# A change to a kernel

A Trainium2 kernel in raw Bass. Each change is traced through the code before it is run; then its result is given, and at the end why.

## The inputs

From the reference program:

~~~python
D_MODEL = 1024
BATCH = 1
SEQ = 512
DEPTH = 2
CHUNK = 64
N_MIXERS = 2
N_A_LAYERS = (DEPTH + 1) // 2
N_B_LAYERS = DEPTH // 2
SGU_CHUNK = 2 * CHUNK
SGU_HALF = D_MODEL
SGU_GROUPS = 16
SGU_GROUP_DIM = SGU_HALF // SGU_GROUPS
RWKV_HEAD_DIM = 64
RWKV_HEADS = D_MODEL // RWKV_HEAD_DIM
DECAY_LORA = 64
AAA_LORA = 64
GATE_LORA = 160
GN_EPS = 64e-5
N_SHIFT_MIX = 6
FFN_DIM = 2816
CONV_WIDTH = 3
RMS_EPS = 1e-6
GRID_W = 64
NORM_EPS = 1e-6
NA_HEADS = 8
NA_HEAD_DIM = 64
NA_WIDTH = NA_HEADS * NA_HEAD_DIM
NA_KH_MAX = 8
NA_KW = 16
SSD_D_INNER = D_MODEL
SSD_HEAD_DIM = 64
SSD_HEADS = SSD_D_INNER // SSD_HEAD_DIM
SSD_GROUPS = 4
SSD_STATE = 128
SSD_CONV = 4
SSD_CHUNK = 128
SSD_CONV_DIM = SSD_D_INNER + 2 * SSD_GROUPS * SSD_STATE
DT_MIN = 0.001
DT_MAX = 0.1
EVEN_SPLITS = [NA_WIDTH, 2 * NA_WIDTH, 3 * NA_WIDTH,
               3 * NA_WIDTH + SSD_D_INNER,
               3 * NA_WIDTH + SSD_D_INNER + SSD_CONV_DIM]
EVEN_MIX_WIDTH = NA_WIDTH + SSD_D_INNER
def setup_inputs(seed=0):
    out = dict(first_inputs(seed))
    for name, value in second_inputs(seed + 1).items():
        if name != "x":
            out[name + "_2"] = value
    return out
def setup_inputs(seed=0):
    import zlib
    import numpy as np
    out = dict(_drawn_inputs(seed))
    spreads = {}
    factors = {'sgu_g_v': 3.076,
     'rwkv_w1': 8.0,
     'rwkv_w2': 8.0,
     'rwkv_a1': 8.0,
     'rwkv_a2': 8.0,
     'rwkv_ln_b': 4.823,
     'na_q_norm_2': 8.0,
     'na_k_norm_2': 8.0,
     'na_rel_bias_2': 8.0,
     'ssd_conv_b_2': 5.096,
     'ssd_D_2': 7.26,
     'ssd_out_norm_2': 3.558,
     'odd_mix_norm_2': 8.0,
     'gqa_q_norm_2': 8.0,
     'gqa_k_norm_2': 8.0,
     'ffn_norm_2': 3.324}
    for name, (base, spread) in spreads.items():
        noise = np.random.default_rng([zlib.crc32(name.encode()), seed]).standard_normal(out[name].shape)
        drawn = base * np.exp(spread * noise) if base else spread * noise
        out[name] = __import__('jax').numpy.asarray(drawn.astype(out[name].dtype))
    for name, factor in factors.items():
        out[name] = (out[name] * factor).astype(out[name].dtype)
    return out
~~~

## The kernel

This version passes the check below. Parts that the changes do not touch are left out, as marked.

~~~python
from contextlib import ExitStack, contextmanager
import numpy as np
import concourse.bass as bass
from concourse import mybir
F32 = mybir.dt.float32
F32R = mybir.dt.float32r
ACT = mybir.ActivationFunctionType
ALU = mybir.AluOpType
AX = mybir.AxisListType.X
P = 128
T = 512
D = 1024
# ... lines 13 to 25 left out
CONST_PARTS = [("ident", P), ("le", P), ("lt", P), ("ge", P), ("block_low", P),
               ("ones", P), ("rot", P), ("window", HD), ("head_rows", HD), ("head_strips", 3 * P), ("centred", 2 * P), ("eps", 2)]
VECTOR_PARTS = [("mix_g", 16), ("ffn_g", 16), ("final_g", 8), ("sgu_b", 16), ("sgu_gv", 8), ("sgu_bs", 16),
                ("mu", 48), ("a0", 8), ("k_k", 8), ("k_a", 8), ("ln_b", 8),
                ("conv_w", 264), ("conv_b", 88), ("even_g", 8), ("ssd_cw", 64), ("ssd_cb", 16),
                ("ssd_D", 16), ("ssd_g", 8), ("dt_bias", 32), ("A_log", 32), ("na_qk", 8), ("odd_g", 8), ("even_in_g", 8),
# ... lines 32 to 40 left out
def build(nc, dram, out):
    with ExitStack() as whole:
# ... lines 43 to 47 left out
        arena = sbuf("arena", [P, 64, T])
# ... lines 49 to 58 left out
        rows = sbuf("rows", [P, 4, T])
# ... lines 60 to 66 left out
        psum = whole.enter_context(nc.psum_tensor("psum", [P, 8, T], F32))
# ... lines 68 to 108 left out
        def con(name, width=P, off=0, rows_=P):
            a = CONST_AT[name] + off
            return const[0:rows_, a:a + width]
        def col(name, i=0, n=1, rows_=slice(0, P)):
            a = VECTOR_AT[name] + i
            if isinstance(i, int):
                return vec[rows_, a:a + n]
            return vec[rows_, bass.ds(a, n)]
# ... lines 117 to 214 left out
        def products(pe, name, rhs, taken, ready=None, bank_free=None, after_first=None, after_unit=None, bank_of=None):
            st = Stream(name)
            def body(g):
                for r in range(st.body):
# ... lines 219 to 236 left out
                        nc.tensor.matmul(psum[:, m, :], high_r[:, r % HIGHS, blk], x_low,
                                         start=False, stop=False)
                        mm = nc.tensor.matmul(psum[:, m, :], ring_low[:, r % R, blk], x_high,
                                              start=False, stop=end)
                    mm.then_inc(unit_done, 1)
                    if first and r == 0 and after_first:
                        after_first()
# ... lines 244 to 249 stand in the diff
            turn = g * (16 * st.body // R) + 16 * ((st.first + r) // R + 1)
            act.wait_ge(slot_filled[r % R], turn)
            wait(act, unit_done, n + (1 - HIGHS))
            nc.scalar.activation(high_r[:, r % HIGHS, 0:nk * P], ring[:, r % R, 0:nk * P], ACT.Copy).then_inc(unit_high, 1)
        def split_low(dve, st, g, r, ops=nc.vector):
            nk = st.place(r % st.body)[2]
            dve.wait_ge(unit_high, g * st.body + (st.first + r + 1))
# ... lines 257 to 345 left out
        def norm(src, dst, n, sums_of, gain, scale, guard, guard_op, parts=None, squares_ready=False):
            with phase("squared", "summed", "guarded", "rooted", "inverted", "spread_done", "scaled", "high_done",
# ... lines 348 to 365 left out
                def _(pe):
                    for i in range(sums):
# ... lines 368 to 372 left out
                        else:
                            t = order[i]
                            nc.tensor.matmul(psum[strip(sums_of.strip_of(t)), 4, :], sums_of.gather(t), work[:, i % 4, :],
                                             start=sums_of.first(t), stop=sums_of.last(t, n)).then_inc(summed, 1)
                    pe.wait_ge(inverted, 1)
                    for i in range(0 if one else n):
                        if i >= 4:
                            pe.wait_ge(scaled, i - 3)
                        nc.tensor.matmul(psum[:, i % 4, :], sums_of.spread(i), rows[strip(sums_of.strip_of(i)), 0, :],
# ... lines 382 to 411 left out
        def strip(q):
            return slice(q * 32, (q + 1) * 32)
        class Heads:
            def order(n):
                return range(n)
            def strip_of(i):
                return i % 4
# ... lines 419 to 424 left out
            def spread(i):
                at = CONST_AT["head_strips"] + i // 4 * P
                return const[strip(i % 4), at:at + P]
        class Groups:
            def order(n):
                return [*range(0, n, 2), *range(1, n, 2)]
            def strip_of(i):
                return i // 2
# ... lines 433 to 438 left out
            def spread(i):
                at = CONST_AT["ident"] + i // 2 * 32
                return const[strip(i // 2), at:at + 1].to_broadcast([32, P])
        def transposes(n, src, read, engines=("scalar", "vector")):
            with phase("turned", "read_act", "read_dve") as (block, turned, read_act, read_dve):
# ... lines 444 to 447 left out
                def _(pe):
                    for j in range(n):
                        if j >= 8:
                            pe.wait_ge(sem[who[j - 8]], upto_[j - 8])
                        for b in range(4):
                            tr = nc.tensor.transpose(psum[:, j % 8, b * P:(b + 1) * P], src(j, b), con("ident"))
# ... lines 454 to 469 left out
        def by_chunk(bank):
            return bank.rearrange("p (c f) -> p c f", c=NCH)
        def to_tokens(src_tile, n, dst):
            transposes(n, lambda j, b: src_tile(j)[:, b * P:(b + 1) * P],
                       lambda eng, j, bank: copy_on(eng, dst[:, :, j * P:(j + 1) * P], by_chunk(bank)))
# ... lines 475 to 485 left out
        class ToEven(Handed):
            def __init__(self):
                super().__init__(XH, XL, lambda i: col("even_in_g", i))
            def squares(self, act, i, m, totalled, gain_squared, gain_used):
# ... lines 490 to 493 left out
                nc.scalar.activation(square_sum[:, :] if first else arena[:, ZS + m % 2, :], tile_of(resid, i), ACT.Square,
                                     scale=col("final_g", i)).then_inc(gain_squared, 1)
# ... lines 496 to 510 left out
        def feed_forward(layer, out_name, out_rhs, out_inputs, out_ready=None, out_bank_free=None):
            up, down = f"up{layer}", f"down{layer}"
            conv, last = layer < 2, layer == 3
            gain = (lambda i: col("ffn_g", i + layer * KD)) if conv else (lambda i: col("ffn2_g", i + (layer - 2) * KD))
# ... lines 515 to 523 left out
            onward = to_even or (Handed(XH, XL, lambda i: col("odd_g", i)) if layer == 2 else None)
            with phase("gain_ready", "gain_squared", "gain_used", "out_taken", "out_squared", "out_summed", "totalled", "guarded", "rooted", "inverted", "scaled", "biased",
# ... lines 526 to 587 left out
                def _(dve):
                    if to_even:
                        nc.vector.tensor_tensor(col("even_in_g", 0, KD), col("final_g", 0, KD), col("even_g", 0, KD),
# ... lines 591 to 629 left out
        def sgu():
# ... lines 631 to 633 left out
            handed = Handed(XI, XR, lambda i: col("mix_g", i))
# ... lines 635 to 645 left out
            with phase(*(f"x_loaded{i}" for i in range(KD)), "vec_loaded", "const_loaded", "ws_loaded", "squared", "added", "totalled",
# ... lines 647 to 675 left out
                def _(pe):
                    def turn_v(j):
# ... lines 678 to 680 left out
                        for c in range(NCH):
                            tr = nc.tensor.transpose(psum[:, 5 + j % 2, c * P:(c + 1) * P], arena[:, VG + j % 2, c * P:(c + 1) * P], con("ident"))
# ... lines 683 to 694 left out
                    def turn_y(j):
# ... lines 696 to 700 left out
                        for c in range(NCH):
                            tr = nc.tensor.transpose(psum[:, 4 + j % 4, c * P:(c + 1) * P], mtv[:, c, j * P:(j + 1) * P], con("ident"))
# ... lines 703 to 749 left out
                def _(act):
                    def gelu(n):
# ... lines 752 to 754 left out
                        nc.scalar.activation(home(n), zs(n), ACT.Gelu, bias=col("sgu_b", n + KD if n < KD else n - KD)).then_inc(taken, 1)
                        if n < KD:
# ... lines 757 to 759 left out
                            nc.scalar.activation(arena[:, VG + n % 2, :], home(n), ACT.Copy, scale=col("sgu_gv", n)).then_inc(gained, 1)
# ... lines 761 to 765 left out
                    def keep_mixed(pair):
                        for g in (2 * pair, 2 * pair + 1):
                            act.wait_ge(mixed, 2 * pair + 2)
                            nc.scalar.activation(mtv[:, :, g * HD:(g + 1) * HD],
                                                 psum[:, 4 + pair % 4, g % 2 * 256:g % 2 * 256 + 256].rearrange("p (c f) -> p c f", c=NCH),
                                                 ACT.Identity, bias=col("sgu_bs", g)).then_inc(kept_act, 1)
# ... lines 772 to 815 left out
                def _(dve):
# ... lines 817 to 821 left out
                    def keep_mixed(pair):
                        for g in (2 * pair, 2 * pair + 1):
                            dve.wait_ge(mixed, 2 * pair + 2)
                            nc.vector.tensor_scalar(mtv[:, :, g * HD:(g + 1) * HD],
                                                    psum[:, 4 + pair % 4, g % 2 * 256:g % 2 * 256 + 256].rearrange("p (c f) -> p c f", c=NCH),
                                                    col("sgu_bs", g), None, ALU.add).then_inc(kept_dve, 1)
# ... lines 828 to 886 left out
        def rwkv():
# ... lines 888 to 989 left out
            def mix(which, i, to):
                return nc.vector.scalar_tensor_tensor(out=to, in0=tile(XX + i), scalar=col("mu", i + which * KD), in1=tile(XN + i),
                                                      op0=ALU.mult, op1=ALU.add)
            with phase("lw1_loaded", "w2_loaded", "a2_loaded", "ones_row",
# ... lines 994 to 1017 left out
                def _(sp):
                    sp.dma_start(span(AA, 5)[:, 0:8 * 288], dram["lora1"]).then_inc(lw1_loaded, 16)
                    sp.dma_start(w2[0:HD + 1, :], dram["lora_w2"]).then_inc(w2_loaded, 16)
                    sp.dma_start(a2[HD:P, :], dram["lora_a2"]).then_inc(a2_loaded, 16)
                    for name in ("rwkv_k", "rwkv_r", "rwkv_v"):
                        load_stream(sp, name)
                    sp.wait_ge(y_done, 8)
                    sp.wait_ge(spread_out, 8 * BLOCKS)
                    sp.dma_start(work[:, 0:3, :], dram["rwkv_post"]).then_inc(post_loaded, 16)
# ... lines 1027 to 1035 stand in the diff
                                         stop=Heads.last(i, KD)).then_inc(gathered, 1)
                    def low_rank(n):
                        if n == 0:
                            pe.wait_ge(lw1_loaded, 16)
                            pe.wait_ge(inverted, 1)
                        pe.wait_ge(low_rank_mixed, 3 * n + 3)
                        for at, m, to, x in ((0, 64, psum[0:HD, 4, :], 0), (64, 64, psum[HD:P, 4, :], 1),
# ... lines 1043 to 1071 left out
                    def spread_and_sum(i):
# ... lines 1073 to 1082 left out
                        nc.tensor.matmul(psum[:, 4 + i % 2, :], Heads.spread(i), inverse[strip(i % 4), 0, :], start=True, stop=True).then_inc(spread_done, 1)
# ... lines 1084 to 1165 left out
                             lambda m: pe.wait_ge(k_taken, 5 + m), after_unit=with_r)
                    token_products("rwkv_v", two_parts(VV, XN))
                    def values(u, j, n=1):
                        c, _, i0 = place(u)
                        f = (2 * i0 + j) * HD
                        return vt[:, c, f:f + n * HD]
                    def carry(u, heads_of_four=range(4)):
# ... lines 1173 to 1178 stand in the diff
                                pe.wait_ge(carried_kept, u)
                        for j in heads_of_four:
                            mm = nc.tensor.matmul(psum[:, 4, j * P:(j + 1) * P], kept(u, N)[:, j, :], solved[u % 2][:, j, :],
                                                  start=True, stop=True)
                        if heads_of_four[-1] == 3:
                            mm.then_inc(carried_done, 1)
                    def corrections_in(u):
# ... lines 1186 to 1191 left out
                        if c:
                            pe.wait_ge(s_kept, 2 * changes_before(u - 1))
                        for j in range(4):
                            if c and j % 2 == 0:
                                nc.tensor.matmul(psum[:, 5, j * HD:(j + 2) * HD], whole_w(i0 + j // 2)[:, cs],
                                                 state[:, i0 + j // 2, :], start=True, stop=False)
                            mm = nc.tensor.matmul(psum[:, 5, j * HD:(j + 1) * HD], kept(u, AK)[:, j, :],
# ... lines 1199 to 1204 stand in the diff
                                ps = slice(g * HD, (g + 1) * HD)
                                mm = nc.tensor.matmul(psum[ps, 5, (4 + j) * HD:(5 + j) * HD], solved[u % 2][ps, j, ps],
                                                      z[ps, j * HD:(j + 1) * HD], start=True, stop=True)
                        mm.then_inc(first_done, 1)
                    def round_of(u, n):
                        if n:
                            pe.wait_ge(round_kept, 3 * u + n)
# ... lines 1212 to 1219 left out
                    def turn_keys(u):
# ... lines 1221 to 1227 left out
                        for w, slot in enumerate((AA, KK)):
                            for i in range(2):
                                tr = nc.tensor.transpose(psum[:, 6, (2 * w + i) * P:(2 * w + i + 1) * P],
                                                         arena[:, slot + i0 + i, cs], con("ident"))
# ... lines 1232 to 1240 left out
                    def turn_bonus(h):
                        for b in range(2):
                            nc.tensor.transpose(psum[:, 7, HALF + b * P:HALF + (b + 1) * P],
                                                bonus_rows[:, h * HALF + b * P:h * HALF + (b + 1) * P], con("ident"))
# ... lines 1245 to 1249 left out
                            pe.wait_ge(g2_kept, n - 3)
                        nc.tensor.matmul(psum[:, n % 4, :], g2[:, n * P:(n + 1) * P], hidden_g, start=True, stop=False)
                    def gate_rest(m):
                        pe.wait_ge(rest_spread, 3)
                        for n in range(m, m + 4):
                            q = slice(n % 4 * 32, n % 4 * 32 + 32)
                            nc.tensor.matmul(psum[:, n % 4, :], g2_rest[q, n // 4 * P:(n // 4 + 1) * P], rows[q, 3, :],
# ... lines 1257 to 1262 stand in the diff
                        if i == 4:
                            pe.wait_ge(applied, 4)
                            pe.wait_ge(last_applied, 1)
                        if i >= 4:
                            pe.wait_ge(gated, i - 3)
                        for c in range(NCH):
                            tr = nc.tensor.transpose(psum[:, 4 + i % 4, c * P:(c + 1) * P], yt[:, c, i * P:(i + 1) * P], con("ident"))
# ... lines 1270 to 1341 left out
                def _(act):
# ... lines 1343 to 1359 left out
                    def after_k(g, m, done):
# ... lines 1361 to 1368 left out
                        nc.scalar.activation(inverse[:, n % 2, :], tile(KK + n), ACT.Square, scale=col("k_k", n)).then_inc(squared, 1)
# ... lines 1370 to 1376 left out
                    def after_r(g, m, done):
# ... lines 1378 to 1380 left out
                        if n < 2:
                            for j in range(4 * n, 4 * n + 4):
# ... lines 1383 to 1386 left out
                                nc.scalar.activation(tile(AA + j), psum[:, 6 + j % 2, :], ACT.Sigmoid, bias=col("a0", j)).then_inc(a_kept, 1)
# ... lines 1388 to 1423 left out
                    def spread(u):
                        if u >= 2:
                            act.wait_ge(first_done, u - 1)
                        if u % 8 == 0:
                            act.wait_ge(turned_back, u // 8 + 1)
                        if u < 2:
                            act.wait_ge(cleared, 2 * u + 1)
                        for b in range(BLOCKS):
                            nc.scalar.activation(solved[u % 2][quarter(b), :, quarter(b)],
                                                 diagonal[u // 8][quarter(b), 4 * (u % 8):4 * (u % 8) + 4, :],
                                                 ACT.Copy).then_inc(spread_out, 1)
                    def after_v(g, m, done):
# ... lines 1436 to 1441 left out
                        elif n == 7:
                            spread(0)
# ... lines 1444 to 1493 left out
                    for u in range(UNITS):
                        if u + 1 < UNITS:
                            spread(u + 1)
# ... lines 1497 to 1521 left out
                def _(dve):
                    nc.vector.tensor_scalar(own_share, col("mu", 2 * KD, KD), -1.0, 1.0, ALU.mult, ALU.add).then_inc(share_ready, 1)
                    dve.wait_ge(inverted, 1)
                    def k_mix(i):
                        dve.wait_ge(k_shared, i + 1)
                        nc.vector.scalar_tensor_tensor(out=tile(VV + i)[:, 1:T], in0=tile(XN + i)[:, 0:T - 1],
                                                       scalar=col("mu", 2 * KD + i), in1=psum[:, 5 + i % 3, 1:T],
                                                       op0=ALU.mult, op1=ALU.add).then_inc(k_mixed, 1)
                    for i in range(KD):
                        nc.vector.scalar_tensor_tensor(out=tile(XN + i), in0=resid[:, i, :], scalar=col("mix_g", 8 + i), in1=psum[:, 4, :],
# ... lines 1532 to 1548 left out
                    def hats(i):
# ... lines 1550 to 1552 left out
                        nc.vector.scalar_tensor_tensor(out=kk, in0=k, scalar=col("k_k", i), in1=psum[:, 4 + i % 2, :],
# ... lines 1554 to 1562 left out
                        nc.vector.scalar_tensor_tensor(out=k, in0=shrink_before, scalar=col("k_a", i), in1=k,
# ... lines 1564 to 1582 left out
                    def mask(u, n):
# ... lines 1584 to 1589 left out
                        bank = score_bank(u, n // 2)
                        by = con("block_low") if kind == N else con("lt") if kind == AK else con("le")
                        at = n % 2 * 2 * P
                        nc.vector.tensor_tensor(kept(u, kind).rearrange("p (i e) t -> p e i t", e=2),
                                                psum[:, bank:bank + 2, at:at + 2 * P].rearrange("p e (i t) -> p e i t", t=P),
# ... lines 1595 to 1656 left out
                    def gate_output(i):
                        dve.wait_ge(y_turned, i + 1)
                        dve.wait_ge(g2_kept, i + 1)
                        nc.vector.scalar_tensor_tensor(out=tile(RR + i), in0=psum[:, 4 + i % 4, :], scalar=col("ln_b", i), in1=tile(KK + i),
# ... lines 1661 to 1778 left out
                         lambda pe: lambda k: pe.wait_ge(o_low_first, k + 1) if k < 4 else pe.wait_ge(o_low_last, k - 3),
                         lambda pe: lambda m: pe.wait_ge(g2_kept, 5 + m))
        def load_bias(sp, h):
            w = WINDOWS[h % 4].rearrange("p (d k) -> p d k", k=64)
            for rr in range(2):
                sp.dma_start(w[rr * 64:(rr + 1) * 64, :, :],
# ... lines 1785 to 1790 stand in the diff
            st = Stream(name)
            x_parts = two_parts(XH, XL)
            cw, cb = VECTOR_AT["ssd_cw"], VECTOR_AT["ssd_cb"]
            dt_raw, dt_rows = arena[:, 62, 0:KD * 32], arena[0:32, 62, :]
            dt_high, dt_low = (rounded(63, 1)[:, 0, a * 256:(a + 1) * 256] for a in range(2))
            xt = span(XT, 8).rearrange("p (c f) -> p c f", c=NCH)
# ... lines 1797 to 1807 left out
            def home(n):
                return arena[:, Q + n if n < CONV else XS + n - CONV if n < VALUES else V + n - VALUES if n < GATES else Z + n - GATES, :]
# ... lines 1810 to 1849 left out
            normed_tile = [rows[:, 1, :], inverse[:, 1, :]]
            (cleared_before, dt_loaded, dt_high_done, dt_low_done, totalled, guarded, rooted, inverted, first_inverted,
             scaled, biased, tap0, tap1, tap3, dt_done, dt_scaled) = even_early
            with phase("silu_done", "normed", "dt_turned", "dt_kept", "abs_done", "exp_done", "ln_done", "gains_done", "dt_ready",
                       "rate_ready", "summed", "sums_kept", "doubled", "picked", "rest", "into_done", "out_of_done", "turned", "parts_high", "parts_low",
                       "xs_turned", "xs_kept", "squared", "gathered", "qk_guarded", "qk_rooted", "qk_inverted", "qk_spread", "qk_done",
                       "spread_done", "argued", "expd", "weighted", "dtx_done", "source_done", "inside_done", "y_kept",
                       "bc_done", "bc_kept", "b_turned", "b_kept", "state_done", "first_kept", "tanh_done", "state_kept",
                       "brought", "brought_scaled", "half_added", "added",
                       "v_turned", "v_kept", "na_scored", "na_biased", "na_maxed", "na_negated", "na_expd", "na_inverted", "na_normed", "na_turned",
                       "na_turned_kept", "pv_done", "out_high", "out_low", "bias_ready",
                       "y_turned", "gated", "gate_squared", "gate_gathered", "gate_low_pool", "gate_rooted", "gate_inverted",
                       "gate_spread", "gate_normed", "gate_high", "gate_low") as \
                    (block, silu_done, normed, dt_turned, dt_kept, abs_done, exp_done, ln_done, gains_done, dt_ready,
                     rate_ready, summed, sums_kept, doubled, picked, rest, into_done, out_of_done, turned, parts_high, parts_low,
                     xs_turned, xs_kept, squared, gathered, qk_guarded, qk_rooted, qk_inverted, qk_spread, qk_done,
                     spread_done, argued, expd, weighted, dtx_done, source_done, inside_done, y_kept,
                     bc_done, bc_kept, b_turned, b_kept, state_done, first_kept, tanh_done, state_kept,
                     brought, brought_scaled, half_added, added,
                     v_turned, v_kept, na_scored, na_biased, na_maxed, na_negated, na_expd, na_inverted, na_normed, na_turned,
                     na_turned_kept, pv_done, out_high, out_low, bias_ready,
                     y_turned, gated, gate_squared, gate_gathered, gate_low_pool, gate_rooted, gate_inverted,
                     gate_spread, gate_normed, gate_high, gate_low):
# ... lines 1873 to 1901 left out
                later = []
                @block.tensor
                def _(pe):
# ... lines 1905 to 1923 left out
                    def turn_rates():
                        pe.wait_ge(dt_scaled, 1)
                        for c in range(NCH):
                            tr = nc.tensor.transpose(psum[:, 6, c * 32:(c + 1) * 32], dt_rows[:, c * CH:(c + 1) * CH], con("ident", 32, 0, 32))
# ... lines 1928 to 1935 left out
                    def turn_sums():
                        pe.wait_ge(doubled, 2)
                        for c in range(NCH):
                            tr = nc.tensor.transpose(psum[0:64, 6, c * P:(c + 1) * P],
                                                     rows[:, 1, 128 + c * 64:192 + c * 64], con("ident"))
                        tr.then_inc(turned, 1)
                    def turn_xs(j):
# ... lines 1943 to 1947 left out
                        for c in range(NCH):
                            tr = nc.tensor.transpose(psum[:, 4 + j % 2, c * P:(c + 1) * P], arena[:, XS + j, c * P:(c + 1) * P], con("ident"))
                        tr.then_inc(xs_turned, 1)
                    def gather(i):
                        pe.wait_ge(squared, i + 1)
                        if i == 0:
                            pe.wait_ge(dt_scaled, 1)
                        nc.tensor.matmul(psum[strip(i % 4), 7, :], Heads.gather(i), work[:, i % 4, :], start=Heads.first(i),
# ... lines 1956 to 1961 stand in the diff
                            pe.wait_ge(qk_done, i - 1)
                        nc.tensor.matmul(psum[:, 6 + i % 2, :], Heads.spread(i), rows[strip(i % 4), 0, :], start=True, stop=True).then_inc(qk_spread, 1)
                    def spread(u):
                        if u < 2:
                            pe.wait_ge(scaled, 21 + u)
                        else:
                            pe.wait_ge(argued, 4 * (u - 1))
                        d = u // 2 + 16 * (u % 2)
                        nc.tensor.matmul(psum[:, u % 2, :], pick[:, d:d + 1].to_broadcast([P, P]), sum_parts[:, :],
                                         start=True, stop=True).then_inc(spread_done, 1)
                    def products_bc(grp):
# ... lines 1973 to 1977 left out
                        for i in range(NCH):
                            s = slice(i * P, (i + 1) * P)
                            mm = nc.tensor.matmul(psum[:, 4, s], arena[:, BT + grp, s], arena[:, CT + grp, s], start=True, stop=True)
                        mm.then_inc(bc_done, 1)
                        for i in range(NCH):
                            s = slice(i * P, (i + 1) * P)
                            tr = nc.tensor.transpose(psum[:, 5, s], arena[:, BT + grp, s], con("ident"))
# ... lines 1985 to 1990 stand in the diff
                            pe.wait_ge(scaled, VALUES)
                        if h >= 2 and not back:
                            pe.wait_ge(y_kept, h - 1)
                        for i in range(NCH):
                            mm = nc.tensor.matmul(psum[:, 2 + h % 2, i * HD:(i + 1) * HD], work[:, u % 4, i * P:(i + 1) * P],
                                                  dtx(u)[:, i, :], start=(back == 0 and i == 0), stop=(back == 1 and i == NCH - 1))
                        mm.then_inc(inside_done, 1)
                    def states(grp, which):
                        if 0 in which:
                            pe.wait_ge(source_done, 8 * (grp + 1))
                            pe.wait_ge(b_kept, grp + 1)
                            pe.wait_ge(bc_kept, 2 * (grp + 1))
                        for k in which:
# ... lines 2004 to 2022 left out
                    def scan_unit(u):
# ... lines 2024 to 2029 left out
                        if u + 3 < UNITS:
                            spread(u + 3)
# ... lines 2032 to 2038 left out
                    def turn_values(j):
                        if j == 0:
                            pe.wait_ge(y_kept, HEADS)
                        if j >= 2:
                            pe.wait_ge(v_kept, j - 1)
                        pe.wait_ge(scaled, VALUES + j + 1)
                        for c in range(NCH):
                            tr = nc.tensor.transpose(psum[:, 2 + j % 2, c * P:(c + 1) * P], arena[:, V + j, c * P:(c + 1) * P], con("ident"))
                        tr.then_inc(v_turned, 1)
# ... lines 2048 to 2053 stand in the diff
                                                      arena[half(e), K + j, :], start=True, stop=True)
                            mm.then_inc(na_scored, 1)
                        if i in (9, 13):
# ... lines 2057 to 2067 stand in the diff
                                                             pr[u % 4][:, e, b * P:(b + 1) * P], con("ident"))
                            tr.then_inc(na_turned, 1)
                        if i >= 4 and (i % 4 or i == 4):
                            weigh_values(i - 4)
                    def weigh_values(u):
                        j, qt = divmod(u, 4)
                        pe.wait_ge(na_turned_kept, u + 1)
# ... lines 2075 to 2081 left out
                    def turn_y(j):
                        if j == 0:
                            pe.wait_ge(added, HEADS)
                        else:
                            pe.wait_ge(gated, j)
                        for c in range(NCH):
                            tr = nc.tensor.transpose(psum[:, 5, c * P:(c + 1) * P], xt[:, c, j * P:(j + 1) * P], con("ident"))
                        tr.then_inc(y_turned, 1)
                    def gather_gated(j):
# ... lines 2091 to 2109 stand in the diff
                        if n == 2:
                            turn_rates()
                        if n == 5:
                            sums()
                        if n == 7:
                            turn_sums()
                        if n in (8, 11):
# ... lines 2117 to 2123 left out
                        if n == VALUES - 2:
                            spread(0)
                            spread(1)
                        if n == VALUES - 1:
                            products_bc(0)
                            spread(2)
# ... lines 2130 to 2139 left out
                        if n >= GATES:
                            for k, i in enumerate(steps_behind(n)):
                                if n % 2 == 0 and n > GATES:
                                    turn_y(n - GATES - 2 + k)
                                step(i)
                            if n == GATES:
                                bring(15)
# ... lines 2147 to 2152 stand in the diff
                            turn_y(i - 9)
                        step(i)
                        if i == 16:
# ... lines 2156 to 2163 stand in the diff
                        act.wait_ge(dt_loaded, 16)
                        nc.scalar.activation(dt_high, dt_raw, ACT.Copy).then_inc(dt_high_done, 1)
                        act.wait_ge(guarded, 2)
                        nc.scalar.activation(work[:, 0, :], inverse[:, 0, :], ACT.Sqrt, scale=1.0 / D).then_inc(rooted, 1)
                        nc.scalar.activation(work[:, 1, :], inverse[:, 1, :], ACT.Sqrt).then_inc(rooted, 1)
                    def read(g, m, done):
                        n = g * R + m
# ... lines 2171 to 2175 left out
                        if n > GATES and n % 2:
                            for z in (n - 1, n):
# ... lines 2178 to 2182 left out
                                nc.scalar.activation(normed_tile[z % 2], home(z), ACT.Tanh, scale=0.5).then_inc(tanh_done, 1)
# ... lines 2184 to 2250 left out
                    def gate_divisors():
# ... lines 2252 to 2254 left out
                        nc.scalar.activation(rows[:, 0, :], rows[:, 0, :], ACT.Exp, scale=-0.5).then_inc(gate_inverted, 1)
                    def gated_high(i):
                        act.wait_ge(gate_normed, i + 1)
                        nc.scalar.activation(rounded(XT)[:, i, :], normed_tile[i % 2], ACT.Copy).then_inc(gate_high, 1)
                    def square_gated(j):
# ... lines 2260 to 2262 left out
                        nc.scalar.activation(square[j % 2], arena[:, Z + j, :], ACT.Square).then_inc(gate_squared, 1)
                    def beside(n):
                        if n == 1:
                            act.wait_ge(cleared_before, 1)
                        if n == 3:
# ... lines 2268 to 2271 left out
                            nc.scalar.activation(small[:, 0:32], col("A_log", 0, 32), ACT.Exp).then_inc(gains_done, 1)
# ... lines 2273 to 2329 left out
                def _(dve):
# ... lines 2331 to 2397 left out
                    def keep(h):
                        dve.wait_ge(inside_done, 2 * h + 2)
                        y = xt[:, :, h * HD:(h + 1) * HD]
                        nc.vector.scalar_tensor_tensor(out=y, in0=y, scalar=col("ssd_D", h),
                                                       in1=psum[:, 2 + h % 2, 0:4 * HD].rearrange("p (c f) -> p c f", c=NCH),
                                                       op0=ALU.mult, op1=ALU.add).then_inc(y_kept, 1)
                    def scan_unit(u):
# ... lines 2405 to 2407 left out
                        nc.vector.tensor_tensor(work[:, u % 4, :], work[:, u % 4, :], masked(u // 8, u % 2), ALU.mult).then_inc(weighted, 1)
# ... lines 2409 to 2427 left out
                    def step(i):
# ... lines 2429 to 2445 left out
                        if 1 <= i < STEPS + 1:
                            u = i - 1
                            dve.wait_ge(na_expd, 2 * (u + 1))
                            if u >= 8:
                                dve.wait_ge(na_normed, 2 * (u - 7))
                            nc.vector.reciprocal(two(rc, u), two(sm, u)).then_inc(na_inverted, 1)
                    def low(i):
                        if i % 2:
                            return
# ... lines 2455 to 2465 stand in the diff
                        x = arena[:, Z + j, :]
                        nc.vector.scalar_tensor_tensor(out=x, in0=normed_tile[j % 2], scalar=1.0, in1=x, op0=ALU.add, op1=ALU.mult).then_inc(silu_done, 1)
                        dve.wait_ge(y_turned, j + 1)
                        dve.wait_ge(silu_done, 16 + j + 1)
                        nc.vector.tensor_tensor(arena[:, Z + j, :], psum[:, 5, :], arena[:, Z + j, :], ALU.mult).then_inc(gated, 1)
                    def beside(n):
                        if n == 0:
# ... lines 2473 to 2478 left out
                        if n == 3:
                            dve.wait_ge(dt_turned, 1)
                            nc.vector.tensor_tensor(by_dt(U), by_dt(psum[:, 6, 0:128]), col("dt_bias", 0, 32).unsqueeze(1).to_broadcast([P, NCH, 32]),
# ... lines 2482 to 2490 left out
                        if n == 6:
# ... lines 2492 to 2495 left out
                            nc.vector.tensor_tensor(pick[:, :], con("ident", 32), con("ident", 32, 32), ALU.add).then_inc(picked, 1)
# ... lines 2497 to 2502 left out
                        if 2 <= n < 10:
# ... lines 2504 to 2506 left out
                            nc.vector.scalar_tensor_tensor(out=x, in0=x, scalar=col("final_g", n - 2), in1=inverse[:, 1, :],
# ... lines 2508 to 2514 left out
                        if n in (15, 17, 19, 21):
                            for i in (n - 15, n - 14):
                                x = arena[:, Q + i, :]
                                dve.wait_ge(qk_spread, i + 1)
                                nc.vector.scalar_tensor_tensor(out=x, in0=x, scalar=col("na_qk", i), in1=psum[:, 6 + i % 2, :],
# ... lines 2520 to 2549 left out
                def _(pool):
# ... lines 2551 to 2572 left out
                    for h in range(HEADS):
                        for u in (2 * h, 2 * h + 1):
                            if u >= 8:
                                pool.wait_ge(inside_done, u - 7)
                            nc.gpsimd.tensor_tensor(dtx(u), head_of(h), tiles_of(DT, h + 16 * (u % 2)).to_broadcast([P, NCH, HD]),
                                                    ALU.mult).then_inc(dtx_done, 1)
                        for u in (2 * h, 2 * h + 1):
                            pool.wait_ge(dtx_done, 2 * h + 2)
# ... lines 2581 to 2592 left out
                    for i in range(STEPS):
                        if i % 2 and i // 4 + 1 < PAIRS:
                            window(2 * (i // 4 + 1) + i % 4 // 2)
                        pool.wait_ge(na_inverted, i + 1)
                        for e in range(2):
                            x = pr[i % 4][:, e, :]
                            nc.gpsimd.tensor_scalar(x, x, one(rc, i, e), None, ALU.mult).then_inc(na_normed, 1)
                    for i in range(1, KD, 2):
                        pool.wait_ge(gate_high, i + 1)
                        nc.gpsimd.tensor_tensor(rounded(Z)[:, i, :], normed_tile[1], rounded(XT)[:, i, :].bitcast(F32),
# ... lines 2603 to 2610 stand in the diff
                        pe.wait_ge(gate_low_pool if k % 2 else gate_low, (k - 2) // 2)
                return ready
            feed_forward(2, "even_out", lambda k: two_parts(K, Q, 4)(k) if k < 4 else two_parts(XT, Z)(k - 4), None, even_out_ready)
        def gqa():
            Q, K, V, COS, SIN, VT, OUT = 8, 16, 18, 20, 21, 22, 0
            TILES, VALUES, name, after = 12, 10, "qkv", "odd_out"
            st = Stream(name)
# ... lines 2618 to 2643 left out
            with phase("rope_loaded", "squared", "gathered", "head_rooted", "head_inverted", "head_spread", "head_scaled", "rotated",
# ... lines 2645 to 2662 left out
                def _(pe):
# ... lines 2664 to 2667 left out
                    def gather(s):
# ... lines 2669 to 2674 left out
                        nc.tensor.matmul(psum[strip(i % 4), 4, :], Heads.gather(i), work[:, s % 4, :], start=Heads.first(i),
                                         stop=Heads.last(i, count)).then_inc(gathered, 1)
                    def spread(s):
                        part, i, _ = in_part(s)
                        pe.wait_ge(head_inverted, part + 1)
                        if 3 <= s <= FIRST:
                            pe.wait_ge(sin_done, s - 2 if s < FIRST else FIRST)
                        elif s > FIRST:
                            pe.wait_ge(sin_done, s)
                        nc.tensor.matmul(psum[:, turn_bank(s), :], Heads.spread(i), rows[strip(i % 4), part, :],
                                         start=True, stop=True).then_inc(head_spread, 1)
# ... lines 2686 to 2688 left out
                    def turn_values(j):
                        pe.wait_ge(scaled, scaled_before + VALUES + j + 1)
                        pe.wait_ge(sin_done, 4 + j)
                        for c in range(NCH):
                            tr = nc.tensor.transpose(psum[:, 5 + j, c * P:(c + 1) * P], arena[:, V + j, c * P:(c + 1) * P], con("ident"))
                        tr.then_inc(v_turned, 1)
                    def beside(n):
# ... lines 2696 to 2701 left out
                        if n in (8, 10):
                            for s in range(3 * (n - 8) // 2, 3 * (n - 8) // 2 + 3):
                                spread(s)
# ... lines 2705 to 2707 left out
                    def step(i):
# ... lines 2709 to 2723 left out
                        if 3 <= i < STEPS + 3:
# ... lines 2725 to 2732 left out
                            for e in range(2):
                                for b in range(4):
                                    tr = nc.tensor.transpose(psum[:, 4 + e, b * P:(b + 1) * P],
                                                             pr[u % 4][:, e, b * P:(b + 1) * P], con("ident"))
# ... lines 2737 to 2744 left out
                            for b in range(4):
                                for e in range(2):
                                    mm = nc.tensor.matmul(psum[half(e), 6, qt * P:(qt + 1) * P], vt[:, b, value_cols(j, e)],
                                                          pt[u % 2][:, e, b * P:(b + 1) * P], start=(b == 0), stop=(b == 3))
                            mm.then_inc(pv_done, 1)
                        if 1 <= i <= 8:
                            if i % 2:
# ... lines 2752 to 2757 stand in the diff
                @block.scalar
                def _(act):
                    def square(s):
                        act.wait_ge(scaled, scaled_before + s + 1)
                        if s >= 4:
                            act.wait_ge(gathered, s - 3)
                        nc.scalar.activation(work[:, s % 4, :], home(s), ACT.Square).then_inc(squared, 1)
# ... lines 2765 to 2822 left out
                def _(dve):
# ... lines 2824 to 2828 left out
                    def head_scale(s):
                        dve.wait_ge(head_spread, s + 1)
                        x = home(s)
                        nc.vector.scalar_tensor_tensor(out=x, in0=x, scalar=col("gqa_qk", s + 8 if s < 2 else s - 2), in1=psum[:, turn_bank(s), :],
# ... lines 2833 to 2923 left out
def constants():
# ... lines 2925 to 2940 left out
    parts = dict(ident=np.eye(P), le=p <= f, lt=p < f, ge=p >= f, block_low=p // BLOCK > f // BLOCK,
# ... lines 2942 to 2953 left out
def layouts(a):
# ... lines 2955 to 3004 left out
    spread = lambda v: np.broadcast_to(v, (P, v.size))
    twice = lambda v: np.concatenate([v, v])[:, None]
    vectors = dict(
# ... lines 3008 to 3014 left out
        ssd_D=spread(a["ssd_D_2"][0]), ssd_g=cols(a["ssd_out_norm_2"]),
        dt_bias=spread(a["ssd_dt_bias_2"].reshape(-1)), A_log=spread(a["ssd_A_log_2"].reshape(-1)),
# ... lines 3017 to 3033 left out
~~~

## The check

Each version is built for the chip and then run in the instruction-level simulator with its race detector on. The run must end, and the outputs must be finite and agree with the reference within bounds. A version can fail by a data race, a semaphore race, a deadlock, NaN or inf, wrong values, a read of memory that it has not written, or a refusal by the build. The simulator fills memory that was never written with NaN and refuses most reads of bytes that still belong to an earlier tile.

## Change 1, to the kernel above

~~~diff
--- before.py
+++ after.py
@@ -244,6 +244,9 @@
                     if after_unit:
                         after_unit(g * st.body + r)
             loop(pe, st.groups, body, st.unrolled)
+        def occupy(bank, n):
+            for _ in range(n):
+                nc.tensor.matmul(psum[:, bank, 0:2 * P], con("ident"), con("ident", 2 * P), start=True, stop=True)
         def split_high(act, st, g, r):
             nk = st.place(r % st.body)[2]
             n = g * st.body + (st.first + r)
@@ -1027,9 +1030,11 @@
                     sp.dma_start(rows[:, 0:2, :], dram["lora_g2"]).then_inc(g2_loaded, 16)
                 @block.tensor
                 def _(pe):
+                    occupy(6, 4)
                     nc.tensor.matmul(psum[:, 4, :], con("ones"), square_sum[:, :], start=True, stop=False)
                     pe.wait_ge(last_squared, 1)
                     nc.tensor.matmul(psum[:, 4, :], con("ones"), inverse[:, 1, :], start=False, stop=True).then_inc(totalled, 1)
+                    occupy(6, 13)
                     def gather(i):
                         pe.wait_ge(squared, i + 1)
                         nc.tensor.matmul(psum[strip(i % 4), 7, :], Heads.gather(i), inverse[:, i % 2, :], start=Heads.first(i),
@@ -1173,6 +1178,7 @@
                         if heads_of_four[0] == 0:
                             if u == 0:
                                 pe.wait_ge(diagonal_kept, 8 * BLOCKS)
+                                occupy(6, 5)
                             pe.wait_ge(masked, 4 * u + 1 if u else 2)
                             pe.wait_ge(spread_out, BLOCKS * (u + 1))
                             if u:
@@ -1199,6 +1205,8 @@
                                                   values(u, j), start=(c == 0), stop=(c == 0 or j % 2 == 1))
                         mm.then_inc(z_done, 1)
                     def solve_blocks(u):
+                        if u == 0:
+                            occupy(6, 2)
                         pe.wait_ge(z_kept, u + 1)
                         for j in range(4):
                             for g in range(2):
@@ -1257,6 +1265,7 @@
                                              start=False, stop=True).then_inc(g2_done, 1)
                     def turn_output(i):
                         if i == 0:
+                            occupy(4, 4)
                             pe.wait_ge(applied, 1)
                         if i == 3:
                             pe.wait_ge(y_kept, UNITS)
@@ -1785,6 +1794,7 @@
                              dram["na_bias"][h, 1 - rr:15 - rr, :, :].rearrange("d c k -> c d k")).then_inc(bias_loaded, 16)
         WINDOWS = [span(36 + 2 * i, 2)[:, 0:14 * 64] for i in range(4)]
         def even():
+            GATE_BANKS = (5, 7, 6, 5)
             Q, K, V, Z, XS, BT, CT, XT, VT = 8, 12, 16, 20, 28, 36, 40, 0, 60
             CONV, VALUES, GATES, TILES = 8, 24, 28, 36
             name = "even_in"
@@ -1956,6 +1966,7 @@
                                          stop=Heads.last(i, KD)).then_inc(gathered, 1)
                     def spread_qk(i):
                         if i == 0:
+                            occupy(7, 2)
                             pe.wait_ge(qk_inverted, 1)
                             pe.wait_ge(parts_low, 1)
                         if i >= 2:
@@ -1985,6 +1996,8 @@
                         tr.then_inc(b_turned, 1)
                     def inside(u):
                         h, back = u // 2, u % 2
+                        if u % 8 in (0, 6):
+                            occupy(7, 2)
                         pe.wait_ge(dtx_done, u + 1)
                         pe.wait_ge(weighted, u + 1)
                         if u == 0:
@@ -2048,6 +2061,8 @@
                     def step(i):
                         if i < STEPS:
                             j, qt = divmod(i, 4)
+                            if i == 2:
+                                occupy(5, 3)
                             wait(pe, na_biased, 2 * i)
                             for e in range(2):
                                 mm = nc.tensor.matmul(psum[:, e, :], arena[half(e), Q + j, qt * P:(qt + 1) * P],
@@ -2057,11 +2072,13 @@
                             weigh_values(i - 5)
                         if 3 <= i < STEPS + 3:
                             u = i - 3
-                            pe.wait_ge(na_normed, 2 * u + 2)
                             if u:
                                 pe.wait_ge(na_turned_kept, u)
                             else:
                                 pe.wait_ge(v_kept, PAIRS)
+                            if i in (6, 10, 14):
+                                occupy(2, 5)
+                            pe.wait_ge(na_normed, 2 * u + 2)
                             for e in range(2):
                                 for b in range(4):
                                     tr = nc.tensor.transpose(psum[:, 2 + e, b * P:(b + 1) * P],
@@ -2091,19 +2108,20 @@
                         pe.wait_ge(gate_squared, j + 1)
                         nc.tensor.matmul(psum[strip(Groups.strip_of(j)), 6, :], Groups.gather(j), square[j % 2], start=Groups.first(j),
                                          stop=Groups.last(j, KD)).then_inc(gate_gathered, 1)
-                    def spread_gated(i):
-                        if i == 0:
-                            pe.wait_ge(gate_inverted, 1)
+                    def spread_gated(g):
+                        if g == 0:
                             pe.wait_ge(scaled, TILES)
                             pe.wait_ge(gated, KD)
-                        if i >= 2:
-                            pe.wait_ge(gate_normed, i - 1)
-                        nc.tensor.matmul(psum[:, (5, 7)[i % 2], :], Groups.spread(i), rows[strip(Groups.strip_of(i)), 0, :],
+                            pe.wait_ge(gate_inverted, 1)
+                        if g == 3:
+                            pe.wait_ge(gate_normed, 2)
+                        nc.tensor.matmul(psum[:, GATE_BANKS[g], :], Groups.spread(2 * g), rows[strip(Groups.strip_of(2 * g)), 0, :],
                                          start=True, stop=True).then_inc(gate_spread, 1)
                     later.append(spread_gated)
                     def beside(n):
                         if n == 0:
                             totals()
+                            occupy(7, 1)
                             rates()
                         if n == 1:
                             pe.wait_ge(cleared_before, 1)
@@ -2147,6 +2165,7 @@
                             if n % 2 and n > GATES + 2:
                                 gather_gated(n - GATES - 3)
                                 gather_gated(n - GATES - 2)
+                    occupy(7, 10)
                     products(pe, name, x_parts, scaled, after_unit=beside, bank_of=bank_of)
                     for i in LAST_STEPS:
                         if i < 17:
@@ -2156,8 +2175,6 @@
                             gather_gated(6)
                             gather_gated(7)
                             weigh_values(12)
-                    for k in range(4):
-                        spread_gated(k)
                 @block.scalar
                 def _(act):
                     def start():
@@ -2455,11 +2472,11 @@
                         dve.wait_ge(gate_high, i + 1)
                         nc.vector.tensor_tensor(rounded(Z)[:, i, :], normed_tile[0], rounded(XT)[:, i, :].bitcast(F32), ALU.subtract).then_inc(gate_low, 1)
                     def normed_of(i):
-                        dve.wait_ge(gate_spread, i + 1)
+                        dve.wait_ge(gate_spread, i // 2 + 1)
                         if i >= 2:
                             low(i - 2)
                             dve.wait_ge(gate_low_pool if i % 2 else gate_low, i // 2)
-                        nc.vector.scalar_tensor_tensor(out=normed_tile[i % 2], in0=arena[:, Z + i, :], scalar=col("ssd_g", i), in1=psum[:, (5, 7)[i % 2], :],
+                        nc.vector.scalar_tensor_tensor(out=normed_tile[i % 2], in0=arena[:, Z + i, :], scalar=col("ssd_g", i), in1=psum[:, GATE_BANKS[i // 2], :],
                                                        op0=ALU.mult, op1=ALU.mult).then_inc(gate_normed, 1)
                     def gate(j):
                         dve.wait_ge(tanh_done, j + 1)
@@ -2603,8 +2620,12 @@
                                                 ALU.subtract).then_inc(gate_low_pool, 1)
             def even_out_ready(pe):
                 def ready(k):
-                    if 4 <= k < 8:
-                        later[0](k)
+                    if k == 3:
+                        later[0](0)
+                        later[0](1)
+                    if k == 4:
+                        later[0](2)
+                        later[0](3)
                     if k < 4:
                         pe.wait_ge(out_low, k + 1)
                     else:
@@ -2752,6 +2773,7 @@
                                 spread(FIRST + i // 2)
                             else:
                                 rotate(FIRST + i // 2 - 1)
+                    occupy(7, 8)
                     products(pe, name, two_parts(XH, XL), scaled, after_unit=beside, bank_of=bank_of)
                     for i in range(STEPS + 4):
                         step(i)
~~~

### Trace

1. Hunks in order.
- New helper `occupy(bank, n)`: n matmuls, `ident` against 256 columns of constants, into columns 0:256 of one bank; no semaphore.
- rwkv start: `occupy(6, 4)` before the totals in bank 4, `occupy(6, 13)` after them.
- `carry(0)`: `occupy(6, 5)`; `solve_blocks(0)`: `occupy(6, 2)`; `turn_output(0)`: `occupy(4, 4)`.
- even: `GATE_BANKS = (5, 7, 6, 5)`.
- `spread_qk(0)`: `occupy(7, 2)`; `inside(u)`: `occupy(7, 2)` at u%8 of 0 or 6.
- `step`: `occupy(5, 3)` at i=2, `occupy(2, 5)` at i=6, 10, 14, and the `na_normed` wait placed later.
- `spread_gated` goes from 8 spreads to 4; `beside(0)` gets `occupy(7, 1)`; `occupy(7, 10)` before the even products; the four calls at the end of the block go.
- `normed_of` waits for `gate_spread` at `i // 2 + 1` and reads `GATE_BANKS[i // 2]`.
- `even_out_ready` calls spreads 0, 1 at k=3 and 2, 3 at k=4; gqa gets `occupy(7, 8)`.

2. Legality of `occupy`. Stationary is const[0:128, 128 columns], moving is 256 columns (`ident` and `le`, adjacent in `CONST_PARTS`), output 256 fp32 = 1024 bytes, within one 2 KiB bank. Both operands are slices of the same tensor with one dtype. Constants were loaded and used by PE transposes in sgu. `start=True, stop=True` leaves no open group. The Trainium skill's PSUM page states that `first_mm` clears the written bits of the whole bank on the touched quadrants, so an open accumulation in the same bank would be damaged; each site needs that check too.

3. rwkv start. Does bank 6 still hold an output tile of the earlier product? The next PE line reads `square_sum[:, :]` with no wait, while only `last_squared` guards `inverse[:, 1, :]`. So the summed squares of the earlier tiles are already ordered before PE enters, and tile 6 precedes the last one. Bank 6 is chosen. The 13 later matmuls touch bank 6, while the totals are in 4 and `gather` accumulates in 7. The `k_shared` tiles in banks 5 to 7 are produced by PE for DVE to read; matmuls complete in program order, so those products land after the fillers.

4. `carry(0)` and `solve_blocks(0)`, bank 6. Printed users are the sigmoid reading `psum[:, 6 + j % 2, :]` (`a_kept`) and `turn_keys` writing bank 6. The `a` values feed the key work, and `carry(0)` comes after `diagonal_kept` at 8*BLOCKS, which rests on scores of all units' diagonals. So the sigmoid reads are long done. `score_bank` and the place of `turn_keys(0)` relative to `carry(0)` are left out; no printed line puts live data in bank 6 there.

5. `turn_output(0)`, `occupy(4, 4)` before `applied >= 1`. Bank 4 was the output of `carry`, read under `carried_kept`. The last unit's rounds consume the kept value, and its y follows on PE. The first `applied` concerns yt, the transposes' source. The last `carried_kept` wait is in omitted lines; the dependence chain through the rounds and y supports that bank 4 is read by then.

6. Start of even, `occupy(7, 10)`. Does bank 7 hold an unread tile of the down product? The line following is `products(pe, name, x_parts, scaled, ...)` without a `ready` argument, so the matmuls read XH and XL of all 8 inputs with no per-tile wait. Those of tile 7 come from the output tile 7. PE must therefore already be ordered behind its read when it enters. The same argument covers gqa's `occupy(7, 8)`, whose products also have no `ready`. Between `totals()` and `rates()`, the printed gather into bank 7 starts only later.

7. `spread_qk(0)`. `gather(i)` for i = 0..7 accumulates in bank 7; the divisor chain reads it and ends in `qk_inverted`. The new `occupy(7, 2)` stands before `pe.wait_ge(qk_inverted, 1)`. Program order protects the writes of the gathers but not the read by `qk_guarded`. Is that read ordered otherwise? DVE first needs `qk_spread` at n=15, so the spread is issued near there, after product units whose low weights come from DVE's `split_low` and whose banks wait on `scaled`. Those waits can put PE behind the guard op. Its exact place, lines 2508 to 2514, and the PE call are left out. This remains a real risk, not shown as a fault.

8. `inside(u)`, bank 7, u = 0, 6, 8, 14, .... The last printed qk reader of bank 7 is DVE at n=21, and the scan begins after n=23. `inside` itself writes 2 and 3, `spread` 0 and 1, `products_bc` 4 and 5. The banks of `states` and `bring` are omitted, so bank 7 is not shown busy.

9. `step`, bank 5 at i=2. Two transposes `turn_y(0)`, `turn_y(1)` start at n=30 (n - 28 - 2 + k). The 15 steps 0..14 fall in n = 28..35, so step 2 comes about n=29, before bank 5 carries y. `b_kept` readers of bank 5 are past. `bring`'s bank is again unseen. Bank 2 at i=6: u=3, and the filler comes after `na_turned_kept >= 3`, the same wait that freed banks 2 and 3 for the transposes. The data wait `na_normed >= 8` still precedes the transposes of `pr`. Closed, likewise at i=10 and 14.

10. Halved gate spreads. `Groups.spread(i)` and `strip_of(i)` depend on `i // 2` only, so spread(2g) serves tiles 2g and 2g+1. Counts: i=0,1 wait for 1; i=2,3 for 2; i=6,7 for 4; exactly 4 increments come. Banks: tiles 0,1 read 5; 2,3 read 7; 4,5 read 6; 6,7 read 5. Reuse of 5 at g=3 waits `gate_normed >= 2`, both readers done. Bank 6 held the gathered squares; `gate_inverted`, waited at g=0, follows the read by the divisor chain. Bank 5's y reads end at `gated >= 8`.

11. Moved calls. Does the end of the even phase form a barrier that would now starve `normed_of(0)`? Pool in even waits `gate_high` up to 8, which before the change already needed spreads issued in the next phase. So no barrier exists. At k=3 PE has waited `out_low` 1..3, then issues g=0, 1; at k=4 it issues g=2, waits `gate_normed >= 2` (needs only g=0), issues g=3, then waits `gate_low >= 1`. DVE's `normed_of(2)` needs `gate_high >= 1`, from ACT after `normed_of(0)`. No cycle in these lines. Whether the first weight split or `out_low` sits behind `normed_of(0)` on DVE or ACT is not printed; tiles 4..7 already had to be supplied mid-product.

12. Output tiles of `even_out`: the first tile's ready(11) waits `gate_low_pool >= 4`, which follows `gate_high` 8 and thus the last normed read. Later tiles cannot overwrite a bank being read.

13. Weighing. The gate rewrite is consistent in counts and banks. The riskiest access is the filler in bank 7 before `qk_inverted`; no printed line closes it fully, only the product waits near n=15 make it plausible. If it fails, a PSUM race comes first; next a deadlock from the moved spreads. The printed lines show no certain fault, so a pass is forecast.

Verdict before the run: it passes the check (chance of passing: 66 in 100).

### Result

The version failed with a data race.

~~~text
PsumBankConflict: PSUM bank conflict (core 0): Activation WRITE(psum) and the earlier PE WRITE(psum) both use PSUM bank 6, partitions 0-31, and nothing orders them: the earlier instruction is PE instruction #2265 and engine Activation is only synchronized with PE instructions through #2252.
Prior Instruction I-3318 :  PE Matmult out=[dt.float32@psum_set+3072:[[4096, 128], [1, 256]]] in=[dt.float32@const_set:[[1666, 128], [1, 256]], dt.float32@const_set:[[1666, 128], [1, 128]]] start_tensor_calc=True stop_tensor_calc=True tile_size=(128, 128) tile_position=(0, 0) 
Current Instruction I-5598 : ACT Activation wait:S[normed_2]>=2 out=[dt.float32@psum_set+3072:[[4096, 128], [1, 512]]] in=[dt.float32@arena_set+512:[[32768, 128], [1, 512]], 0, dt.float32@roots_set+1:[[64, 128], [1, 1]], 0] func=ActivationFunctionType.Copy 
~~~

## Trying a fix

The filler is PE #2265, 256 columns in bank 6. Activation knows PE through #2252, exactly 13 earlier: the closing totals matmul before `occupy(6, 13)`. Activation's write is a Copy of arena tile 1, scaled by a column of roots, after `normed_2` reaches 2. It is likely the `k_shared` share that `k_mix(1)` reads from `psum[:, 5 + i % 3, 1:T]`, so step 3 wrongly names PE as its producer. Nothing after `totalled` orders the 13 fillers before that write. They need a bank that PE writes next. Banks 5 to 7 carry shares and 4 the totals; bank 0 is likely a product bank, its old reader ordered by `last_squared`. In `spread_qk`, `occupy(7, 2)` also precedes the wait that covers the gathers' reader; `qk_guarded` likely marks that read.

~~~diff
--- before.py
+++ after.py
@@ -1035,5 +1035,5 @@
                     pe.wait_ge(last_squared, 1)
                     nc.tensor.matmul(psum[:, 4, :], con("ones"), inverse[:, 1, :], start=False, stop=True).then_inc(totalled, 1)
-                    occupy(6, 13)
+                    occupy(0, 13)
                     def gather(i):
                         pe.wait_ge(squared, i + 1)
@@ -1967,4 +1967,5 @@
                     def spread_qk(i):
                         if i == 0:
+                            pe.wait_ge(qk_guarded, 1)
                             occupy(7, 2)
                             pe.wait_ge(qk_inverted, 1)
~~~

The 13 fillers leave the banks into which Activation writes, and a later product in bank 0 follows them in PE order. The four earlier ones stay covered by `totalled`. The added wait likely lies on the chain to `qk_inverted`, so it should bring no cycle. Risks are an unprinted user of bank 0 at this start, and a later filler in bank 6 or 7 meeting an unprinted reader, which the first stop hid. Chance of passing: 70 in 100.

The patched version failed with a data race.

~~~text
PsumBankConflict: PSUM bank conflict (core 0): DVE READ(psum) and the earlier PE WRITE(psum) both use PSUM bank 7, partitions 0-31, and nothing orders them: the earlier instruction is PE instruction #6583 and engine DVE is only synchronized with PE instructions through #6580. Two engines may not access one 2048-byte PSUM bank within the same 32-partition quadrant at the same time, reads included and whether or not their bytes overlap (here partitions 0-127 on PE and 0-127 on DVE): the bank is one single-ported RAM per partition and the hardware does not arbitrate. On trn2 the NEFF runs to completion and NRT reports TRAINIUM_NC_ERROR_TYPE_PSUM_COLLISION (NRT_EXEC_COMPLETED_WITH_ERR, code 1004), a colliding read can return corrupted data and a colliding Activation or DVE write is mostly dropped; measured for every pairing of a PE write, an Activation read or write and a DVE read or write in one block, clean across quadrants and across banks. Order the two with a semaphore wait, or put them on different banks. (neuron-cc's scheduler fences such pairs, in a pass concourse does not run; T
~~~

### A second try, on top of the first

The first fault is gone; another that it hid shows. The message is cut before its instruction lines: PE #6583 wrote bank 7, and DVE, then reading it, knew PE only through #6580. A full-bank filler without a semaphore likely came last. The likely site is `inside`: `occupy(7, 2)` at `u % 8` of 0 follows no wait that covers the DVE read of bank 7. In the scan `spread` holds banks 0 and 1, `inside` 2 and 3, and `products_bc` 4 and 5, so the value products beside it likely land in bank 7. Step 8 counted only qk readers there. Both filler units have `back` 0, so their own bank `2 + h % 2` serves, once the printed waits on `scaled` and `y_kept` precede the filler.

~~~diff
--- before.py
+++ after.py
@@ -1998,12 +1998,12 @@
                     def inside(u):
                         h, back = u // 2, u % 2
-                        if u % 8 in (0, 6):
-                            occupy(7, 2)
-                        pe.wait_ge(dtx_done, u + 1)
-                        pe.wait_ge(weighted, u + 1)
                         if u == 0:
                             pe.wait_ge(scaled, VALUES)
                         if h >= 2 and not back:
                             pe.wait_ge(y_kept, h - 1)
+                        if u % 8 in (0, 6):
+                            occupy(2 + h % 2, 2)
+                        pe.wait_ge(dtx_done, u + 1)
+                        pe.wait_ge(weighted, u + 1)
                         for i in range(NCH):
                             mm = nc.tensor.matmul(psum[:, 2 + h % 2, i * HD:(i + 1) * HD], work[:, u % 4, i * P:(i + 1) * P],
~~~

The filler now takes the bank that the same unit overwrites next, after the waits that already guard that overwrite, and the next reader waits for `inside_done`. The same four waits remain and only their order changes, so no cycle arises. The main risk is that the cut message came from another filler in bank 7, at the start of even or beside the totals; bank 5 in `step` is also unproved. Chance of passing: 60 in 100.

The patched version passed the check.

The run reports no race with the 13 fillers in bank 0. The lines that would show who else uses bank 0 around them are left out, and the patch was not run on a chip. That `inside` held the second fault was a guess at left-out lines, borne out by the pass; which DVE read of bank 7 the fillers met is not printed. "A full-bank filler" is false: `occupy` writes columns `0:2 * P`, half a bank. The fillers of `inside` now follow the `scaled` and `y_kept` waits. The added `qk_guarded` wait, possibly unneeded, was not tested alone.

## Why change 1 failed

The rule is in the message and in the Trainium skill's PSUM page: two engines on one bank and quadrant need an order, whichever columns they touch. An increment orders its waiters behind its own matmul and the PE work before it, not behind fillers issued after it. Before the change PE had no unordered write to bank 6 between the `totalled` matmul and Activation's write, since that version passed the check.

The second fault falls under the same rule with a reader. PE program order puts a filler after the product, but not after another engine's read of it. A PE wait that covers that read, directly or through a later event, does so, as `y_kept` does for banks 2 and 3. Before the change `inside` did not write bank 7.

A chip has no order here either. The Trainium skill's PSUM page says such a collision raises `PSUM_COLLISION` and mostly drops the ScalarE write. Whether the two overlap in time was not run.

The trace in hindsight. Step 3 went wrong: "The `k_shared` tiles in banks 5 to 7 are produced by PE for DVE to read". The producer was assumed. Printed code pointed elsewhere: `own_share` is one minus `mu`, one column per tile, and `k_mix` adds the PSUM term to the shifted tile times `mu`. A term scaled per partition is natural for ACT or DVE. The trace then leaned on PE program order, which orders no other engine's write.

Step 8 let bank 7 pass because it was "not shown busy", with the banks of `states` and `bring` unseen. It did not ask where the products beside the scan go. The patched version moves these fillers to a bank whose readers PE has awaited, and the report in bank 7 is gone.

Step 4's list of the printed users of bank 6 is incomplete: it leaves out `k_mix`, whose `psum[:, 5 + i % 3, 1:T]` is bank 6 at i=1. Neither message concerns `carry(0)` or `solve_blocks(0)`.

Step 6 argued that old data had been read, not that the next non-PE access was ordered. Step 9's "about n=29" is an estimate, since the body of `steps_behind` is not printed.

Step 7's danger, `occupy(7, 2)` before `qk_inverted`, stays a suspicion. The patched version puts a wait on `qk_guarded` before it, but no run shows whether it raced without that wait. Step 13 ranked it as the riskiest access, while the first report was at the fillers that step 3 had closed. Neither message reports anything about the gate rewrite of steps 10 and 11.

To carry over. When filler matmuls without an increment are added to a PSUM bank, find the accesses to that bank by any engine on both sides of them. A later access by another engine, a write included, needs a wait, direct or through other engines, that covers a PE matmul, transpose or drain after the last filler; an increment just before the fillers orders none of them. An earlier access by another engine, a read included, needs a PE wait before the first filler that covers it, directly or through a later event.
